# Differential attention with retention, then convolution with windowed sink attention

A Trainium2 kernel in raw Bass, and a series of changes to it. Each change is traced through the code, then its result is given.

The tensor engine walks over `PIECES` weight pieces, four per unit, and accumulates projections in the four banks of `proj` with three products of high and low float32r parts. After each half-piece it runs the attention steps that `STEPS[(n, half)]` lists; ACT and DVE loop over the same lists and do their share of each step. Scores go to `score`, the steps' transposes pass through `bank_t`, and attention outputs collect in `bank_o`. `T_USE` numbers every step that uses `bank_t`, and `t_done` and `t_free` count these steps' fills and releases in that order. Further counting semaphores such as `av_done`, `o_normed` and `evacuated` order the other hand-overs between engines.

## The inputs

The reference program's inputs, by name, type and shape:

~~~text
x: float32 [1, 512, 1024]
norm_w: float32 [1, 1024]
w_in: float32 [1, 1024, 3584]
q_norm_w: float32 [1, 64]
k_norm_w: float32 [1, 64]
lambda_q1: float32 [1, 64]
lambda_k1: float32 [1, 64]
lambda_q2: float32 [1, 64]
lambda_k2: float32 [1, 64]
subln_w: float32 [1, 128]
ret_decay_fwd: float32 [1, 4]
ret_decay_bwd: float32 [1, 4]
w_out: float32 [1, 1024, 1024]
norm_g_2: float32 [1, 1024]
w_in_2: float32 [1, 1024, 8704]
conv_w_2: float32 [1, 3, 1024]
q_norm_g_2: float32 [1, 64]
k_norm_g_2: float32 [1, 64]
sinks_2: float32 [1, 16]
w_conv_out_2: float32 [1, 1024, 1024]
w_attn_out_2: float32 [1, 1024, 1024]
gate_b_2: float32 [1, 2048]
w_out_2: float32 [1, 1024, 1024]
~~~

## The kernel

This version passes the check below. Parts that the changes do not touch are left out, as marked.

~~~python
from contextlib import ExitStack
import concourse.bass as bass
from concourse import mybir
F32 = mybir.dt.float32
F32R = mybir.dt.float32r
I32 = mybir.dt.int32
ALU = mybir.AluOpType
ACT = mybir.ActivationFunctionType
AXX = mybir.AxisListType.X
P = 128
S = 512
ST = S // P
D = 1024
KC = D // P
EPS = 1e-6
LAMBDA_INIT = 0.8 - 0.6
HD = 64
QK_SCALE = HD ** -0.5
DA_HEADS = 4
RET_HEADS = 4
KV_HEADS = 4
GROUP = 4
TAB = (2 * ST - 1) * P
CENTRE = (ST - 1) * P
BIG = 1e30
R_GATE = 3 * KC
R_KW = R_GATE + 2 * KC
ROWS = R_KW + 5
SLOTS = 4
RSQRT_SEED = 0x5F3759DF
NAT, TRA = "natural", "transposed"
(U_K, U_Q, U_V, U_RQK, U_RV, U_GA, U_GR, U_O0, U_O1, U_KV, U_Q20, U_Q21, U_Z0, U_Z1) = range(14)
U_CONV = 14
U_GATE_A = U_CONV + KC
U_GATE_B = U_GATE_A + KC // 2
U_OUT = U_GATE_B + KC // 2
UNITS = U_OUT + 2
PIECES = 4 * UNITS
# ... lines 39 to 41 left out
        return [
            (NAT, [("w_in", 512)]), (NAT, [("w_in", 0)]), (NAT, [("w_in", 1024)]),
            (TRA, [("w_in", 2048 + P * j) for j in range(4)]), (NAT, [("w_in", 2560)]),
            (TRA, [("w_in", 1536 + P * j) for j in range(4)]), (TRA, [("w_in", 3072 + P * j) for j in range(4)]),
            (NAT, [("w_out", 0)]), (NAT, [("w_out", 512)]),
            (NAT, [("w_in_2", K2)]), (NAT, [("w_in_2", Q2)]), (NAT, [("w_in_2", Q2 + 512)]),
            (TRA, [("w_in_2", Z2 + P * j) for j in range(4)]),
            (TRA, [("w_in_2", Z2 + 512 + P * j) for j in range(4)])][u]
    if u < U_GATE_A:
        t = u - U_CONV
        return TRA, [("w_in_2", c + P * t) for c in (CV, CC, CB, CZ)]
    if u < U_OUT:
        t = 2 * ((u - U_GATE_A) % (KC // 2))
        gate, other = (G2, "w_conv_out_2") if u < U_GATE_B else (G2 + D, "w_attn_out_2")
        return TRA, [("w_in_2", gate + P * t), (other, P * t), ("w_in_2", gate + P * t + P), (other, P * t + P)]
    return NAT, [("w_out_2", 512 * (u - U_OUT))]
UNIT = [unit_columns(u) for u in range(UNITS)]
NATURAL_BEFORE = [sum(UNIT[v][0] == NAT for v in range(u)) for u in range(UNITS)]
def tile_number(u, j):
    return 8 + 4 * u + j + (8 if u >= U_KV else 0)
DA_STEPS = DA_HEADS * ST
WIN_STEPS = ST * KV_HEADS
DA_FIRST = 4 * U_RQK
WIN_FIRST = 4 * U_Z0 + 5
def steps_after(n, half):
    out = []
    if (n, half) == (4 * U_Q + 2, 1):
        out += [("KT", j) for j in range(4)]
    if (n, half) == (4 * U_V + 2, 1):
        out += [("QT", j) for j in range(4)]
    if (n, half) == (4 * U_Q20 + 2, 1):
        out += [("KT2", j) for j in range(4)]
    if (n, half) == (4 * U_Q21 + 2, 1):
        out += [("QT2", j) for j in range(4)]
    if (n, half) == (4 * U_Z0 + 2, 1):
        out += [("QT2", 4 + j) for j in range(4)]
    g = 2 * (n - DA_FIRST) + half
    if 3 <= g < DA_STEPS + 3:
        out.append(("AV", g - 3))
    if 2 <= g < DA_STEPS + 2:
        out.append(("TW", g - 2))
    if 0 <= g < DA_STEPS:
        out.append(("S", g))
    r = g - DA_STEPS - 1
    if 2 <= r < DA_STEPS + 2:
        out.append(("RA", r - 2))
    if 0 <= r < DA_STEPS:
        out.append(("RS", r))
    finals = {19: 0, 21: 1, 23: 2, 25: 3, 27: 4, 29: 5, 33: 6, 36: 7}
    if g in finals:
        out.append(("F", finals[g]))
    a = 2 * (n - WIN_FIRST) + half
    if 4 <= a < WIN_STEPS + 4:
        out.append(("F2", a - 4))
    if 0 <= a < WIN_STEPS:
        out.append(("S2", a))
    if 1 <= a < WIN_STEPS + 1:
        out.append(("TPa", a - 1))
    if 2 <= a < WIN_STEPS + 2:
        out.append(("AV2", a - 2))
    if 1 <= a < WIN_STEPS + 1:
        out.append(("TPb", a - 1))
    s = a - (WIN_STEPS + 5)
    if 0 <= s < 2 * KC and s % 2 == 0:
        out.append(("OS", s // 2))
    return out
STEPS = {(n, half): steps_after(n, half) for n in range(PIECES) for half in range(2)}
BANK_T_USERS = ("KT", "QT", "TW", "F", "KT2", "QT2", "TPa", "TPb", "F2")
T_USE = {}
for _n in range(PIECES):
    for _half in range(2):
        for _step in STEPS[(_n, _half)]:
            if _step[0] in BANK_T_USERS:
                T_USE[_step] = len(T_USE)
def tiles_done(n, half):
    u, q = divmod(n, 4)
    if UNIT[u][0] == TRA:
        return [(u, q)] if half == 1 else []
    return [(u, 2 * half), (u, 2 * half + 1)] if q == 3 else []
def build(nc, a):
    with ExitStack() as ctx:
        def sb(name, shape, dt=F32, stack=ctx):
            return stack.enter_context(nc.sbuf_tensor(name, shape, dt))
        def sem(name):
            return ctx.enter_context(nc.semaphore(name))
        w_raw = sb("w_raw", [P, SLOTS, D])
        w_hi = sb("w_hi", [P, SLOTS, D], F32R)
        w_lo = sb("w_lo", [P, SLOTS, D], F32R)
        xt_hi = sb("xt_hi", [P, KC, S], F32R)
        xt_lo = sb("xt_lo", [P, KC, S], F32R)
        ident = sb("ident", [P, P])
        mask = sb("mask", [P, 2 * P])
        rows = sb("rows", [ROWS, P]); cols = sb("cols", [P, ROWS])
# ... lines 135 to 200 left out
        proj = ctx.enter_context(nc.psum_tensor("proj", [P, SLOTS, S], F32))
        score = ctx.enter_context(nc.psum_tensor("score", [P, 2, S], F32))
        bank_t = ctx.enter_context(nc.psum_tensor("bank_t", [P, S], F32))
        bank_o = ctx.enter_context(nc.psum_tensor("bank_o", [P, S], F32))
# ... lines 205 to 214 left out
        piece_done = sem("piece_done")
        natural_done = sem("natural_done")
        evacuated = [sem(f"evacuated{b}") for b in range(SLOTS)]
        xt_done = sem("xt_done")
        xt_hi_done = sem("xt_hi_done")
        setup = sem("setup")
        setup_mask = sem("setup_mask")
        diff_done = sem("diff_done")
        ssq_done = sem("ssq_done")
        xs_done = sem("xs_done")
        dec_abs = sem("dec_abs"); dec_exp = sem("dec_exp")
        lam_sum = sem("lam_sum"); lam_exp = sem("lam_exp")
        weights_ready = sem("weights_ready")
        sq_done = sem("sq_done"); sq_used = sem("sq_used")
        heads_done = sem("heads_done")
        t_done = sem("t_done"); t_free = sem("t_free")
        scores_done = sem("scores_done"); score_read = sem("score_read")
        neg_max = sem("neg_max"); exp_done = sem("exp_done"); weight_done = sem("weight_done")
        av_done = sem("av_done"); o_free = sem("o_free"); o_normed = sem("o_normed")
        decay_arg = sem("decay_arg"); decay_done = sem("decay_done")
        ret_scores = sem("ret_scores"); ret_weight = sem("ret_weight")
        th_done = sem("th_done"); mixed = sem("mixed")
        scores2 = sem("scores2"); score2_read = sem("score2_read"); neg_max2 = sem("neg_max2")
        exp2_done = sem("exp2_done"); av2_done = sem("av2_done"); o2_normed = sem("o2_normed")
        o2_split = sem("o2_split"); yc_done = sem("yc_done"); merged = sem("merged")
        cv_zero = sem("cv_zero")
        act_chain = sem("act_chain"); dve_chain = sem("dve_chain"); pool_chain = sem("pool_chain")
        out_written = sem("out_written")
        def wait_tile(eng, u, j):
            if UNIT[u][0] == NAT and j < 3:
                eng.wait_ge(natural_done, 3 * NATURAL_BEFORE[u] + j + 1)
            else:
                eng.wait_ge(piece_done, 4 * u + j + 1)
        def wait_evacuated(eng, u, j):
            eng.wait_ge(evacuated[j], tile_number(u, j) // 4 + 1)
        def bank(u, j):
            return proj[:, j, :]
        N_PARAMS = 18
        block = ctx.enter_context(nc.Block())
        @block.sync
        def _(sp):
            for s in range(ST):
                sp.dma_start(x_in[:, s, :], a["x"][0, s * P:(s + 1) * P, :]).then_inc(x_landed[s], 16)
            for n in range(PIECES):
                u, q = divmod(n, 4)
                kind, cols = UNIT[u]
                if n >= SLOTS:
                    sp.wait_ge(w_split, n - SLOTS + 1)
                if kind == NAT:
# ... lines 264 to 278 left out
        def _(pool):
            pool.memset(ident[:], 0.0).then_inc(pool_chain, 1)
            pool.wait_ge(pool_chain, 1)
            pool.affine_select(out=ident[:], in_=ident[:], compare_op=ALU.not_equal, fill=1.0, base=0,
                               pattern=[[-1, P]], channel_multiplier=1).then_inc(setup, 1)
            pool.iota(table[:, 0, :].bitcast(I32), pattern=[[1, TAB]], base=-CENTRE, channel_multiplier=-1).then_inc(setup, 1)
# ... lines 285 to 291 left out
            def split(n, slot):
                pool.tensor_scalar(w_hi[:, slot, :], w_raw[:, slot, :], 1.0, 1.0, ALU.mult, ALU.mult).then_inc(hi_done, 1)
                pool.wait_ge(hi_done, n + 1)
                pool.tensor_tensor(w_lo[:, slot, :], w_raw[:, slot, :], w_hi[:, slot, :].bitcast(F32),
                                   ALU.subtract).then_inc(w_split, 1)
# ... lines 297 to 306 left out
        def _(act):
# ... lines 308 to 320 left out
            def done(ins):
                chain[0] += 1
                ins.then_inc(act_chain, 1)
                act.wait_ge(act_chain, chain[0])
# ... lines 325 to 327 left out
            def take_xt(b):
                for i in range(8):
                    half, s = divmod(i, ST)
                    act.wait_ge(xt_done, 8 * b + i + 1)
                    act.activation(xt_hi[:, 4 * half:4 * half + 4, s * P:(s + 1) * P],
                                   proj[:, s, :].rearrange("p (k r) -> p k r", k=4), ACT.Copy).then_inc(xt_hi_done, 1)
# ... lines 334 to 339 left out
            def square(dst, src):
                if squares[0]:
                    act.wait_ge(sq_used, squares[0])
                act.activation(dst, src, ACT.Square).then_inc(sq_done, 1)
                squares[0] += 1
            last_tanh = ()
            for n in range(PIECES):
                for half in range(2):
                    for u, j in tiles_done(n, half):
# ... lines 349 to 354 left out
                        if u in (U_K, U_Q):
                            if u == U_Q:
                                act.wait_ge(t_done, T_USE[("KT", 3)] + 1)
                            act.activation(stage[:, j, :], b, ACT.Copy).then_inc(evacuated[j], 1)
                            wait_evacuated(act, u, j)
                            square(sq[:], stage[:, j, :])
                        elif u in (U_V, U_RV):
                            act.activation((va if u == U_V else vr)[:, j, :], b, ACT.Copy).then_inc(evacuated[j], 1)
                        elif u == U_RQK:
                            act.activation(rqkT[:, j, :], b, ACT.Copy, scale=1.0 if j < 2 else QK_SCALE).then_inc(evacuated[j], 1)
# ... lines 365 to 376 left out
                        elif u in (U_Q20, U_Q21):
                            if u == U_Q20:
                                act.wait_ge(heads_done, 8 + ST)
                            else:
                                act.wait_ge(t_done, T_USE[("QT2", 3)] + 1)
                            act.activation(stage2[:, j, :], b, ACT.Copy).then_inc(evacuated[j], 1)
                            wait_evacuated(act, u, j)
# ... lines 384 to 401 left out
                    for kind, m in STEPS[(n, half)]:
                        if kind in ("KT", "QT"):
                            if (kind, m) == ("KT", 0):
                                act.wait_ge(weights_ready, 1)
                            act.wait_ge(t_done, T_USE[(kind, m)] + 1)
                            act.activation((kT if kind == "KT" else qT)[:, m, :], bank_t[:], ACT.Copy,
                                           scale=(kw if kind == "KT" else qws[:])).then_inc(t_free, 1)
                        elif kind == "TW":
                            act.wait_ge(t_done, T_USE[(kind, m)] + 1)
                            if m >= 2:
                                act.wait_ge(av_done, m - 1)
                            act.activation(wT[:, m % 2, :], bank_t[:], ACT.Copy).then_inc(t_free, 1)
                        elif kind == "S":
                            act.wait_ge(neg_max, m + 1)
# ... lines 416 to 419 left out
                        elif kind in ("AV", "RA") and m % ST == ST - 1:
                            h = m // ST + (DA_HEADS if kind == "RA" else 0)
                            act.wait_ge(av_done, ST * h + ST)
                            if h >= 4:
                                act.wait_ge(t_done, T_USE[("F", h - 4)] + 1)
                            o = o_raw[:, h % 4, :, :].rearrange("p i v -> p (i v)")
                            act.activation(o, bank_o[:], ACT.Copy).then_inc(o_free, 1)
                            act.wait_ge(o_free, h + 1)
                            square(sq[:], o)
                        elif kind in ("KT2", "QT2"):
                            act.wait_ge(t_done, T_USE[(kind, m)] + 1)
                            act.activation((kT2 if kind == "KT2" else qT2)[:, m, :], bank_t[:], ACT.Copy,
                                           scale=(k2w if kind == "KT2" else q2ws[:])).then_inc(t_free, 1)
                        elif kind == "S2":
                            width = P if m < KV_HEADS else 2 * P
# ... lines 435 to 439 left out
                        elif kind == "TPa":
                            act.wait_ge(t_done, T_USE[(kind, m)] + 1)
                            if m >= 2:
                                act.wait_ge(av2_done, m - 1)
                            chunks = 1 if m < KV_HEADS else 2
                            act.activation(pT[:, m % 2, 0, :].rearrange("p (r x) -> p r x", r=2)[:, :, 0:chunks * P],
                                           bank_t[:].rearrange("p (r x) -> p r x", r=2)[:, :, 0:chunks * P],
                                           ACT.Copy).then_inc(t_free, 1)
                    g = 2 * (n - DA_FIRST) + half
                    if DA_STEPS - 1 <= g < DA_STEPS - 1 + 4 * RET_HEADS and (g - DA_STEPS + 1) % 4 == 0:
# ... lines 450 to 452 left out
                    if (n, half) == (4 * U_GR + 3, 1):
                        act.wait_ge(scores_done, DA_STEPS)
                        act.dma_start(x1[:], a["x"][0].rearrange("(t p) d -> p t d", p=P)).then_inc(x_again, 16)
                        act.wait_ge(av_done, DA_STEPS)
                        act.dma_start(norm_2, a["norm_g_2"][0, :].partition_broadcast(P)).then_inc(norm_2_landed, 16)
                    if (n, half) == (4 * U_O1 + 3, 1):
                        take_xt(1)
        @block.vector
        def _(dve):
            chain = [0]
            def done(ins):
                chain[0] += 1
                ins.then_inc(dve_chain, 1)
                dve.wait_ge(dve_chain, chain[0])
            def rsqrt(n, width):
                v, y, t = rs_v[:, 0:n], rs_y[:, 0:n], rs_t[:, 0:n]
                done(dve.tensor_scalar(v, v, 1.0 / width, EPS, ALU.mult, ALU.add))
                done(dve.tensor_scalar(t.bitcast(I32), v.bitcast(I32), 1, None, ALU.logical_shift_right))
                done(dve.tensor_scalar(y.bitcast(I32), t.bitcast(I32), -1.0, float(RSQRT_SEED), ALU.mult, ALU.add))
                for _ in range(3):
                    done(dve.scalar_tensor_tensor(out=t, in0=y, scalar=-0.5, in1=y, op0=ALU.mult, op1=ALU.mult))
                    done(dve.tensor_tensor(t, t, v, ALU.mult))
                    done(dve.scalar_tensor_tensor(out=y, in0=t, scalar=1.5, in1=y, op0=ALU.add, op1=ALU.mult))
            def take_xt_low(b):
                for i in range(8):
                    half, s = divmod(i, ST)
                    dve.wait_ge(xt_hi_done, 8 * b + i + 1)
                    dst = (slice(None), slice(4 * half, 4 * half + 4), slice(s * P, (s + 1) * P))
                    dve.tensor_tensor(xt_lo[dst], proj[:, s, :].rearrange("p (k r) -> p k r", k=4),
                                      xt_hi[dst].bitcast(F32), ALU.subtract).then_inc(evacuated[s], 1)
# ... lines 483 to 520 left out
            def distance_table(h):
                slope = 2.0 ** (-8.0 * (h + 1) / DA_HEADS)
                done(dve.tensor_scalar(table[:, h % 2, :], diff[:], -slope, None, ALU.mult))
                done(dve.scalar_tensor_tensor(out=table[:, h % 2, :], in0=diff[:], scalar=slope, in1=table[:, h % 2, :],
                                              op0=ALU.mult, op1=ALU.max))
            def decay_exponent(h):
                done(dve.tensor_scalar(table[:, h % 2, :], diff[:], neg_log_b[:, h:h + 1], None, ALU.mult))
                dve.scalar_tensor_tensor(out=table[:, h % 2, :], in0=diff[:], scalar=log_g[:, h:h + 1], in1=table[:, h % 2, :],
                                         op0=ALU.mult, op1=ALU.min).then_inc(decay_arg, 1)
            distance_table(0)
            distance_table(1)
            sums = [0]
            def head_sums(dst, buf, heads):
                sums[0] += 1
                dve.wait_ge(sq_done, sums[0])
                dve.tensor_reduce(dst, buf.rearrange("p (h d) -> p h d", h=heads), AXX, ALU.add).then_inc(sq_used, 1)
            tanhs = [0]
            for n in range(PIECES):
                for half in range(2):
# ... lines 540 to 623 left out
                    for kind, m in STEPS[(n, half)]:
                        if kind == "S":
# ... lines 626 to 628 left out
                            if m >= 2:
                                dve.wait_ge(t_done, T_USE[("TW", m - 2)] + 1)
                            for mp in range(2):
                                dve.tensor_tensor_reduce(prob[:, sl, mp, :], score[:, mp, :], table[:, h % 2, CENTRE - i * P:CENTRE - i * P + S],
# ... lines 633 to 645 left out
                        elif kind == "RS":
# ... lines 647 to 650 left out
                            if m < 2:
                                dve.wait_ge(t_done, T_USE[("TW", DA_STEPS - 2 + m)] + 1)
                            else:
                                dve.wait_ge(av_done, DA_STEPS + m - 1)
                            dve.tensor_tensor(prob[:, m % 2, 0, :], score[:, m % 2, :], table[:, h % 2, i * P:i * P + S],
                                              ALU.mult).then_inc(ret_weight, 1)
                            if i == ST - 1 and h + 2 < RET_HEADS:
                                dve.wait_ge(ret_weight, m + 1)
                                decay_exponent(h + 2)
                        elif kind in ("AV", "RA") and m % ST == ST - 1:
                            h = m // ST + (DA_HEADS if kind == "RA" else 0)
                            head_sums(rs_v[:, 0:ST], sq[:], ST)
# ... lines 663 to 666 left out
                        elif kind == "F":
                            dve.wait_ge(t_done, T_USE[(kind, m)] + 1)
                            wait_evacuated(dve, U_GA + m // 4, m % 4)
                            dve.scalar_tensor_tensor(out=gT[:, m, :], in0=bank_t[:], scalar=sub_s[:, 0:1] if m < DA_HEADS else 0.5,
                                                     in1=gT[:, m, :], op0=ALU.mult, op1=ALU.mult).then_inc(t_free, 1)
                            dve.wait_ge(t_free, T_USE[(kind, m)] + 1)
                            done(dve.tensor_copy(mix_hi[:, m, :], gT[:, m, :]))
                            dve.tensor_tensor(mix_lo[:, m, :], gT[:, m, :], mix_hi[:, m, :].bitcast(F32), ALU.subtract).then_inc(mixed, 1)
                        elif kind == "S2":
# ... lines 676 to 680 left out
                            if m >= 2:
                                dve.wait_ge(t_done, T_USE[("TPb", m - 2)] + 1)
                            for r in range(GROUP):
                                last = dve.tensor_tensor_reduce(
                                    prob2[:, m % 2, r, 0:width], score[:, r % 2, (r // 2) * 256:(r // 2) * 256 + width],
                                    mask[:, 2 * P - width:2 * P], 1.0, -3e38, ALU.subtract, ALU.max, mx2[:, m % 4, r:r + 1])
                            last.then_inc(score2_read, 1)
                            dve.wait_ge(score2_read, m + 1)
                            done(dve.scalar_tensor_tensor(out=neg_m2[:, m % 4, :], in0=mx2[:, m % 4, :], scalar=-1.0,
                                                          in1=neg_sink[:, 4 * j:4 * j + 4], op0=ALU.mult, op1=ALU.min))
                            dve.tensor_tensor(sink_m[:, m % 4, :], neg_m2[:, m % 4, :], sink[:, 4 * j:4 * j + 4], ALU.add).then_inc(neg_max2, 1)
                        elif kind == "TPb":
                            dve.wait_ge(t_done, T_USE[(kind, m)] + 1)
                            if m >= 2:
                                dve.wait_ge(av2_done, m - 1)
                            chunks = 1 if m < KV_HEADS else 2
                            dve.tensor_copy(pT[:, m % 2, 1, :].rearrange("p (r x) -> p r x", r=2)[:, :, 0:chunks * P],
                                            bank_t[:].rearrange("p (r x) -> p r x", r=2)[:, :, 0:chunks * P]).then_inc(t_free, 1)
                        elif kind == "AV2":
                            dve.wait_ge(exp2_done, m + 1)
                            done(dve.tensor_tensor(den2[:, m % 4, :], den2[:, m % 4, :], sink_e[:, m % 4, :], ALU.add))
                            done(dve.reciprocal(rec2[:, m % 4, :], den2[:, m % 4, :]))
                            dve.wait_ge(av2_done, m + 1)
                            if m >= 4:
                                dve.wait_ge(t_done, T_USE[("F2", m - 4)] + 1)
                            dve.tensor_tensor(o2n[:, m % 4, :].rearrange("p (r d) -> p r d", r=GROUP),
                                              bank_o[:, 0:256].rearrange("p (r d) -> p r d", r=GROUP),
                                              rec2[:, m % 4, :].unsqueeze(2).broadcast_to([P, GROUP, HD]), ALU.mult).then_inc(o2_normed, 1)
                        elif kind == "F2":
                            i, j = divmod(m, KV_HEADS)
                            dve.wait_ge(t_done, T_USE[(kind, m)] + 1)
                            for c in (2 * j, 2 * j + 1):
                                wait_evacuated(dve, U_Z0 + c // 4, c % 4)
                            g2 = gT2[:, 2 * j:2 * j + 2, i * P:(i + 1) * P]
                            dve.scalar_tensor_tensor(out=g2, in0=bank_t[:, 0:256].rearrange("p (c r) -> p c r", c=2), scalar=0.5,
                                                     in1=g2, op0=ALU.mult, op1=ALU.mult).then_inc(t_free, 1)
                        elif kind == "OS":
                            dve.wait_ge(t_free, T_USE[("F2", WIN_STEPS - 1)] + 1)
                            done(dve.tensor_copy(o2_hi[:, m, :], gT2[:, m, :]))
                            dve.tensor_tensor(o2_lo[:, m, :], gT2[:, m, :], o2_hi[:, m, :].bitcast(F32), ALU.subtract).then_inc(o2_split, 1)
        @block.tensor
        def _(pe):
            def products(out, left, right, first, last):
                pe.matmul(out, left[0], right[0], start=first, stop=False)
                pe.matmul(out, left[0], right[1], start=False, stop=False)
                return pe.matmul(out, left[1], right[0], start=False, stop=last)
            def transposes(step, sources, outs):
                if T_USE[step]:
                    pe.wait_ge(t_free, T_USE[step])
                for src, dst in zip(sources, outs):
                    last = pe.transpose(dst, src, ident[:])
                last.then_inc(t_done, 1)
            def row_transposes(b, xs):
                for i in range(8):
                    half, s = divmod(i, ST)
                    pe.wait_ge(xs_done, ST * b + s + 1)
                    use = half + (0 if b == 0 else tile_number(U_O1, s) // 4 + 1)
                    if use:
                        pe.wait_ge(evacuated[s], use)
                    for k in range(4):
                        c = 4 * half + k
                        last = pe.transpose(proj[:, s, k * P:(k + 1) * P], xs[:, s, c * P:(c + 1) * P], ident[:])
                    last.then_inc(xt_done, 1)
            def quarters(t):
                return [t[:, c * P:(c + 1) * P] for c in range(4)]
            def step(kind, m):
                if kind in ("KT", "QT"):
                    pe.wait_ge(heads_done, ST if kind == "KT" else 2 * ST)
                    transposes((kind, m), [stage[:, s, m * P:(m + 1) * P] for s in range(ST)], quarters(bank_t))
                elif kind == "S":
                    h, i = divmod(m, ST)
                    if m == 0:
                        pe.wait_ge(t_free, T_USE[("QT", 3)] + 1)
                    else:
                        pe.wait_ge(score_read, 2 * m)
                    for mp in range(2):
                        r = slice(mp * HD, (mp + 1) * HD)
                        last = pe.matmul(score[:, mp, :], qT[r, h, i * P:(i + 1) * P], kT[r, h, :], start=True, stop=True)
                    last.then_inc(scores_done, 1)
                elif kind == "TW":
                    pe.wait_ge(weight_done, m + 1)
                    transposes((kind, m), quarters(prob[:, m % 2, 0, :]), quarters(bank_t))
                elif kind == "AV":
                    h, i = divmod(m, ST)
                    pe.wait_ge(t_free, T_USE[("TW", m)] + 1)
                    if m == 0:
                        for j in range(ST):
                            wait_evacuated(pe, U_V, j)
                    if i == 0 and h:
                        pe.wait_ge(o_free, h)
                    for c in range(4):
                        last = pe.matmul(bank_o[:, i * P:(i + 1) * P], wT[:, m % 2, c * P:(c + 1) * P],
                                         va[:, c, h * P:(h + 1) * P], start=(c == 0), stop=(c == 3))
                    last.then_inc(av_done, 1)
                elif kind == "RS":
                    h, i = divmod(m, ST)
# ... lines 777 to 780 left out
                    if m < 2:
                        pe.wait_ge(score_read, 2 * DA_STEPS)
                    else:
                        pe.wait_ge(ret_weight, m - 1)
                    for c in range(4):
                        k = ST - 1 - c
                        last = pe.matmul(score[:, m % 2, c * P:(c + 1) * P], rqkT[r, 2 + h // 2, k * P:(k + 1) * P],
                                         rqkT[r, h // 2, i * P:(i + 1) * P], start=True, stop=True)
                    last.then_inc(ret_scores, 1)
                elif kind == "RA":
                    h, i = divmod(m, ST)
# ... lines 792 to 797 left out
                    for c in range(4):
                        last = pe.matmul(bank_o[:, i * P:(i + 1) * P], prob[:, m % 2, 0, c * P:(c + 1) * P],
                                         vr[:, ST - 1 - c, h * P:(h + 1) * P], start=(c == 0), stop=(c == 3))
                    last.then_inc(av_done, 1)
                elif kind == "F":
                    pe.wait_ge(o_normed, m + 1)
                    transposes((kind, m), [o_raw[:, m % 4, i, :] for i in range(ST)], quarters(bank_t))
                elif kind == "KT2":
                    pe.wait_ge(heads_done, 3 * ST)
                    transposes((kind, m), [k_dup[:, s, m * P:(m + 1) * P] for s in range(ST)], quarters(bank_t))
                elif kind == "QT2":
                    pe.wait_ge(heads_done, (4 + m // 4) * ST)
                    transposes((kind, m), [stage2[:, s, (m % 4) * P:(m % 4 + 1) * P] for s in range(ST)], quarters(bank_t))
                elif kind == "S2":
                    i, j = divmod(m, KV_HEADS)
                    keys = slice(max(i - 1, 0) * P, (i + 1) * P)
                    width = P if i == 0 else 2 * P
                    if m == 0:
                        pe.wait_ge(t_free, T_USE[("QT2", 7)] + 1)
                        pe.wait_ge(ret_weight, DA_STEPS)
                    else:
                        pe.wait_ge(score2_read, m)
                    for r in range(GROUP):
                        half = slice((r % 2) * HD, (r % 2 + 1) * HD)
                        last = pe.matmul(score[:, r % 2, (r // 2) * 256:(r // 2) * 256 + width],
                                         qT2[half, 2 * j + r // 2, i * P:(i + 1) * P], kT2[half, j, keys], start=True, stop=True)
                    last.then_inc(scores2, 1)
                elif kind in ("TPa", "TPb"):
                    pe.wait_ge(exp2_done, m + 1)
                    chunks = 1 if m < KV_HEADS else 2
                    first = 0 if kind == "TPa" else 2
                    pairs = [(r, c) for r in range(2) for c in range(chunks)]
                    transposes((kind, m), [prob2[:, m % 2, first + r, c * P:(c + 1) * P] for r, c in pairs],
                               [bank_t[:, (2 * r + c) * P:(2 * r + c + 1) * P] for r, c in pairs])
                elif kind == "AV2":
                    i, j = divmod(m, KV_HEADS)
                    pe.wait_ge(t_free, T_USE[("TPb", m)] + 1)
                    if m == 0:
                        for s in range(ST):
                            wait_evacuated(pe, U_KV, s)
                        pe.wait_ge(o_free, DA_HEADS + RET_HEADS)
                    else:
                        pe.wait_ge(o2_normed, m)
                    chunks = 1 if i == 0 else 2
                    for r in range(GROUP):
                        for c in range(chunks):
                            tile = i - chunks + 1 + c
                            last = pe.matmul(bank_o[:, r * HD:(r + 1) * HD], pT[:, m % 2, r // 2, (2 * (r % 2) + c) * P:(2 * (r % 2) + c + 1) * P],
                                             v2[:, tile, j * HD:(j + 1) * HD], start=(c == 0), stop=(c == chunks - 1))
                    last.then_inc(av2_done, 1)
                elif kind == "F2":
                    pe.wait_ge(o2_normed, m + 1)
                    transposes((kind, m), [o2n[:, m % 4, c * P:(c + 1) * P] for c in range(2)], quarters(bank_t)[0:2])
            pe.wait_ge(setup, 1)
            row_transposes(0, xs_1)
            pe.wait_ge(params, 16 * N_PARAMS)
            pe.transpose(bank_t[:, 0:ROWS], rows[:], ident[0:ROWS, 0:ROWS]).then_inc(rows_turned, 1)
            for n in range(PIECES):
                u, q = divmod(n, 4)
                slot = n % SLOTS
                if u == U_KV and q == 0:
                    row_transposes(1, xs_2)
                if u in (U_O0, U_O1):
                    left = (mix_hi, mix_lo)
                elif u >= U_OUT:
                    left = (yc_hi, yc_lo)
                else:
                    left = (xt_hi, xt_lo)
                if UNIT[u][0] == NAT:
                    w = [t[:, slot, :].rearrange("p (k c) -> p k c", k=2) for t in (w_hi, w_lo)]
                    order = [(kk, s) for kk in range(2) for s in range(ST)] if q < 3 else [(kk, s) for s in range(ST) for kk in range(2)]
                    for e, (kk, s) in enumerate(order):
                        if q == 0 and kk == 0:
                            pe.wait_ge(evacuated[s], tile_number(u, s) // 4)
                        if u == U_O0 and (s == 0 or q == 3):
                            pe.wait_ge(mixed, 2 * q + kk + 1)
                        if u == U_OUT and (s == 0 or q == 3):
# ... lines 875 to 877 left out
                        k = 2 * q + kk
                        last = products(bank(u, s), [t[:, k, s * P:(s + 1) * P] for t in left], [t[:, kk, :] for t in w],
                                        k == 0, k == KC - 1)
                        if e == 7:
                            last.then_inc(piece_done, 1)
                        elif q == 3 and kk == 1:
                            last.then_inc(natural_done, 1)
                        if e % 4 == 3:
                            for kind, m in STEPS[(n, e // 4)]:
                                step(kind, m)
                else:
# ... lines 889 to 898 left out
                    for k in range(KC):
                        last = products(bank(u, q), [t[:, k, :] for t in w], [t[:, k, :] for t in right], k == 0, k == KC - 1)
                        if k == KC - 1:
                            last.then_inc(piece_done, 1)
                        if k % 4 == 3:
                            for kind, m in STEPS[(n, k // 4)]:
                                step(kind, m)
_INS = ["x", "norm_w", "w_in", "q_norm_w", "k_norm_w", "lambda_q1", "lambda_k1", "lambda_q2", "lambda_k2", "subln_w",
        "ret_decay_fwd", "ret_decay_bwd", "w_out", "norm_g_2", "w_in_2", "conv_w_2", "q_norm_g_2", "k_norm_g_2",
        "sinks_2", "w_conv_out_2", "w_attn_out_2", "gate_b_2", "w_out_2"]
def kernel(**inputs):
# ... lines 910 to 915 left out
    for name in _INS:
        v = _np.ascontiguousarray(inputs[name])
        arrays[f"in_{name}_dram"] = v
        args[name] = nc.dram_tensor(f"in_{name}_dram", v.shape, _mybir.dt.from_np(v.dtype), kind="ExternalInput").ap()
    args["out"] = nc.dram_tensor("out_0_dram", (1, S, D), _mybir.dt.float32, kind="ExternalOutput").ap()
# ... lines 921 to 924 left out
~~~

## The check

Each version is built for the chip and then run in the instruction-level simulator with its race detector on. The run must end, and the outputs must be finite and agree with the reference within bounds. A version can fail by a data race (a PSUM bank conflict among them), a semaphore race, a deadlock, NaN or inf, wrong values, a read of memory that it has not written, or a refusal by the build. The simulator fills memory that was never written with NaN and refuses most reads of bytes that still belong to an earlier tile.

## Change 1, to the kernel above

~~~diff
--- before.py
+++ after.py
@@ -63,18 +63,13 @@
 WIN_STEPS = ST * KV_HEADS
 DA_FIRST = 4 * U_RQK
 WIN_FIRST = 4 * U_Z0 + 5
+TURNS = [("KT", U_Q, 0), ("QT", U_V, 0), ("KT2", U_Q20, 0), ("QT2", U_Q21, 0), ("QT2", U_Z0, 4)]
 def steps_after(n, half):
     out = []
-    if (n, half) == (4 * U_Q + 2, 1):
-        out += [("KT", j) for j in range(4)]
-    if (n, half) == (4 * U_V + 2, 1):
-        out += [("QT", j) for j in range(4)]
-    if (n, half) == (4 * U_Q20 + 2, 1):
-        out += [("KT2", j) for j in range(4)]
-    if (n, half) == (4 * U_Q21 + 2, 1):
-        out += [("QT2", j) for j in range(4)]
-    if (n, half) == (4 * U_Z0 + 2, 1):
-        out += [("QT2", 4 + j) for j in range(4)]
+    for kind, unit, first in TURNS:
+        j = 2 * (n - 4 * unit) + half - 3
+        if 0 <= j < 4:
+            out.append((kind, first + j))
     g = 2 * (n - DA_FIRST) + half
     if 3 <= g < DA_STEPS + 3:
         out.append(("AV", g - 3))
@@ -93,10 +88,10 @@
     a = 2 * (n - WIN_FIRST) + half
     if 4 <= a < WIN_STEPS + 4:
         out.append(("F2", a - 4))
+    if 1 <= a < WIN_STEPS + 1:
+        out.append(("TPa", a - 1))
     if 0 <= a < WIN_STEPS:
         out.append(("S2", a))
-    if 1 <= a < WIN_STEPS + 1:
-        out.append(("TPa", a - 1))
     if 2 <= a < WIN_STEPS + 2:
         out.append(("AV2", a - 2))
     if 1 <= a < WIN_STEPS + 1:
@@ -106,7 +101,7 @@
         out.append(("OS", s // 2))
     return out
 STEPS = {(n, half): steps_after(n, half) for n in range(PIECES) for half in range(2)}
-BANK_T_USERS = ("KT", "QT", "TW", "F", "KT2", "QT2", "TPa", "TPb", "F2")
+BANK_T_USERS = ("KT", "QT", "TW", "F", "KT2", "QT2", "TPa", "TPb")
 T_USE = {}
 for _n in range(PIECES):
     for _half in range(2):
@@ -236,6 +231,7 @@
         th_done = sem("th_done"); mixed = sem("mixed")
         scores2 = sem("scores2"); score2_read = sem("score2_read"); neg_max2 = sem("neg_max2")
         exp2_done = sem("exp2_done"); av2_done = sem("av2_done"); o2_normed = sem("o2_normed")
+        o2_turned = sem("o2_turned"); o2_gated = sem("o2_gated")
         o2_split = sem("o2_split"); yc_done = sem("yc_done"); merged = sem("merged")
         cv_zero = sem("cv_zero")
         act_chain = sem("act_chain"); dve_chain = sem("dve_chain"); pool_chain = sem("pool_chain")
@@ -702,20 +698,20 @@
                             done(dve.reciprocal(rec2[:, m % 4, :], den2[:, m % 4, :]))
                             dve.wait_ge(av2_done, m + 1)
                             if m >= 4:
-                                dve.wait_ge(t_done, T_USE[("F2", m - 4)] + 1)
+                                dve.wait_ge(o2_turned, m - 3)
                             dve.tensor_tensor(o2n[:, m % 4, :].rearrange("p (r d) -> p r d", r=GROUP),
                                               bank_o[:, 0:256].rearrange("p (r d) -> p r d", r=GROUP),
                                               rec2[:, m % 4, :].unsqueeze(2).broadcast_to([P, GROUP, HD]), ALU.mult).then_inc(o2_normed, 1)
                         elif kind == "F2":
                             i, j = divmod(m, KV_HEADS)
-                            dve.wait_ge(t_done, T_USE[(kind, m)] + 1)
+                            dve.wait_ge(o2_turned, m + 1)
                             for c in (2 * j, 2 * j + 1):
                                 wait_evacuated(dve, U_Z0 + c // 4, c % 4)
                             g2 = gT2[:, 2 * j:2 * j + 2, i * P:(i + 1) * P]
-                            dve.scalar_tensor_tensor(out=g2, in0=bank_t[:, 0:256].rearrange("p (c r) -> p c r", c=2), scalar=0.5,
-                                                     in1=g2, op0=ALU.mult, op1=ALU.mult).then_inc(t_free, 1)
+                            dve.scalar_tensor_tensor(out=g2, in0=bank_o[:, 256:512].rearrange("p (c r) -> p c r", c=2), scalar=0.5,
+                                                     in1=g2, op0=ALU.mult, op1=ALU.mult).then_inc(o2_gated, 1)
                         elif kind == "OS":
-                            dve.wait_ge(t_free, T_USE[("F2", WIN_STEPS - 1)] + 1)
+                            dve.wait_ge(o2_gated, WIN_STEPS)
                             done(dve.tensor_copy(o2_hi[:, m, :], gT2[:, m, :]))
                             dve.tensor_tensor(o2_lo[:, m, :], gT2[:, m, :], o2_hi[:, m, :].bitcast(F32), ALU.subtract).then_inc(o2_split, 1)
         @block.tensor
@@ -838,6 +834,8 @@
                         pe.wait_ge(o_free, DA_HEADS + RET_HEADS)
                     else:
                         pe.wait_ge(o2_normed, m)
+                    if m >= 2:
+                        pe.wait_ge(o2_gated, m - 1)
                     chunks = 1 if i == 0 else 2
                     for r in range(GROUP):
                         for c in range(chunks):
@@ -846,8 +844,12 @@
                                              v2[:, tile, j * HD:(j + 1) * HD], start=(c == 0), stop=(c == chunks - 1))
                     last.then_inc(av2_done, 1)
                 elif kind == "F2":
-                    pe.wait_ge(o2_normed, m + 1)
-                    transposes((kind, m), [o2n[:, m % 4, c * P:(c + 1) * P] for c in range(2)], quarters(bank_t)[0:2])
+                    pe.wait_ge(o2_normed, min(m + 2, WIN_STEPS))
+                    if m:
+                        pe.wait_ge(o2_gated, m)
+                    for c in range(2):
+                        last = pe.transpose(bank_o[:, (2 + c) * P:(3 + c) * P], o2n[:, m % 4, c * P:(c + 1) * P], ident[:])
+                    last.then_inc(o2_turned, 1)
             pe.wait_ge(setup, 1)
             row_transposes(0, xs_1)
             pe.wait_ge(params, 16 * N_PARAMS)
~~~

The change spreads the KT, QT, KT2 and QT2 transposes over successive half-pieces, puts TPa before S2, and moves F2 from bank_t to bank_o[:, 256:512] under o2_turned and o2_gated. Two things are to be checked: whether PE writes to bank_o and the DVE's reads of it never overlap between AV2 and F2, and whether stage and stage2 are overwritten only after their last transposes.

At half-piece `a` PE issues F2(a-4), TPa, S2, AV2(a-2), TPb. `bank_o` holds 512 fp32 per partition, one bank, and by the Trainium skill's page "PSUM — Partial Sum Buffer" even disjoint columns of a bank collide. AV2(m) waits for `o2_normed` m and, from m = 2, `o2_gated` m - 1: the DVE's reads of AV2(m-1) and F2(m-2), the results written before it. The next writer, F2(m-1), waits for `o2_normed` m + 1, the read of AV2(m). F2(14) and F2(15) wait for 16, and F2(15) also for `o2_gated` 15. The DVE reads only after `av2_done` or `o2_turned`, so no write meets a read.

`TURNS` puts KT 0 to 3 at (5,1), (6,0), (6,1), (7,0). U_Q's tile 0 overwrites `stage` at (7,0), where ACT first waits for `t_done` 4, KT 3's transposes. KT 3 waits for `heads_done` 4, as KT 0 already did, and for `t_free` 3, from copies ACT lists up to (6,1). QT2 3 is likewise at (47,0), and U_Q21's tiles wait for its `t_done`; its `t_free` comes from QT2 2's copy at (46,1). Both buffers are read before they change.

Verdict: it passes the check.

Result: the version passed the check.

## Change 2, to the kernel above

~~~diff
--- before.py
+++ after.py
@@ -87,7 +87,7 @@
         out.append(("RA", r - 2))
     if 0 <= r < DA_STEPS:
         out.append(("RS", r))
-    finals = {19: 0, 21: 1, 23: 2, 25: 3, 27: 4, 29: 5, 33: 6, 36: 7}
+    finals = {19: 0, 21: 1, 23: 2, 25: 3, 27: 4, 29: 5, 32: 6, 35: 7}
     if g in finals:
         out.append(("F", finals[g]))
     a = 2 * (n - WIN_FIRST) + half
~~~

The change issues the last two F steps, 6 and 7, one half-piece earlier, at g of 32 and 35. Two things are to be checked: whether o_normed can reach 7 and 8 without work that the PE issues only after those F steps, and whether T_USE, t_done and t_free still agree on the order in which bank_t is used.

RA(m) stands at g = m + 19, so heads 6 and 7 end with RA(11) at g = 30 and RA(15) at g = 34. There ACT waits for `av_done` 28 and 32 and for F(2) and F(3), listed at 23 and 25, then copies `bank_o` and squares it; the DVE's `head_sums` follows in the same RA steps. F(6) at 32 waits for `o_normed` 7 and F(7) at 35 for 8. RS(15), which RA(15) consumes, is at g = 32 and is appended before F. PE thus issues RA(11) before F(6) and RA(15) before F(7).

`T_USE` numbers steps in the order PE issues them. KT, QT and TW take 0 to 23, F takes 24 to 31, and KT2 starts at 32 in piece 42. TW ends at g = 17, so the moved steps pass no other user and stay 30 and 31. F(6) waits for `t_free` 30, the DVE's read of F(5) at g = 29; F(7) waits for 31, the read of F(6) at g = 32. The DVE waits for `t_done` 31 and 32. The gate tiles they need, U_GR 2 and 3, come from pieces 26 and 27, before pieces 28 and 29.

Verdict: it passes the check.

Result: the version passed the check.

## Change 3, to the kernel above

~~~diff
--- before.py
+++ after.py
@@ -96,11 +96,11 @@
     if 0 <= a < WIN_STEPS:
         out.append(("S2", a))
     if 1 <= a < WIN_STEPS + 1:
-        out.append(("TPa", a - 1))
+        out.append(("TPb", a - 1))
     if 2 <= a < WIN_STEPS + 2:
         out.append(("AV2", a - 2))
-    if 1 <= a < WIN_STEPS + 1:
-        out.append(("TPb", a - 1))
+    if 4 <= a < WIN_STEPS + 4:
+        out.append(("F2", a - 4))
     s = a - (WIN_STEPS + 5)
     if 0 <= s < 2 * KC and s % 2 == 0:
         out.append(("OS", s // 2))
~~~

In the window part of steps_after, the change lists TPb in the place of TPa, before AV2, and F2 in the place of TPb, after AV2. Two things are to be checked: whether both halves of pT[:, m % 2] are written for each m before AV2 reads them, and whether T_USE gives each bank_t step the index at which t_done and t_free count it.

`pT[:, m % 2, 0, :]` is written by ACT under `elif kind == "TPa"`, and `pT[:, m % 2, 1, :]` by the DVE under `elif kind == "TPb"`. The new lists hold no TPa, so the ACT branch never runs. TPb(0), at a = 1, fills half 1 of slot 0. At a = 2 PE reaches AV2(0), which waits for `t_free` at `T_USE[("TPb", 0)] + 1` = 45; the DVE's copy of TPb(0) supplies it. Its first matmul has r = 0 and takes `pT[:, 0, 0, 0:P]`, the half that TPa was to write. The read finds bytes never written as `pT`; a chip would multiply whatever lay there.

`T_USE` is a second fault. TPb(0) to TPb(2) take 44 to 46. At a = 4 F2(0) gets 47, TPb(3) gets 48, and the repeated F2(0) is renumbered `len(T_USE)` = 49. PE's first F2(0) would want `t_free` 49 with only 47 numbered uses of `bank_t` before it, and would never proceed. That stands at a = 4, two half-pieces after AV2(0), so the read of `pT` is met first.

Verdict: it reads memory that it has not written, or goes out of bounds.

Result: the version read memory that it had not written, or went out of bounds.

~~~text
RuntimeError: Attempt to read data for sbuf tensor pT (id: 81) accessed memory that's potentially conflicting with
  - mix_lo (line 124, 
~~~
